# A change to a kernel

A Trainium2 kernel in Tile. Each change is traced through the code before it is run; then its result is given, and at the end why.

## The inputs

From the reference program:

~~~python
D_MODEL = 1024
BATCH = 1
SEQ = 512
DEPTH = 1
N_META = 16
D_FF = 2816
D_CONV = 512
CONV_WIDTH = 31
D_SSM = 512
SSM_GROUP = 16
N_SSM_GROUPS = D_SSM // SSM_GROUP
SSM_STATE = 64
N_BRANCHES = 2
D_IN = 2 * D_CONV + D_SSM + N_BRANCHES * D_MODEL
DT_MIN = 1e-3
DT_MAX = 1e-1
EPS = 1e-6
kernel_name = "hybrid_meta_conformer_conv_s5_gated_macaron"
~~~

The reference program's inputs, by name, type and shape:

~~~text
x: float32 [1, 512, 1024]
meta_tokens: float32 [16, 1024]
ffn1_norm: float32 [1, 1024]
ffn1_w1: float32 [1, 1024, 2816]
ffn1_w3: float32 [1, 1024, 2816]
ffn1_w2: float32 [1, 2816, 1024]
mix_norm: float32 [1, 1024]
w_in: float32 [1, 1024, 3584]
b_gate: float32 [1, 2048]
conv_dw: float32 [1, 31, 512]
conv_dw_b: float32 [1, 512]
conv_ln_g: float32 [1, 512]
conv_ln_b: float32 [1, 512]
conv_proj: float32 [1, 512, 1024]
ssm_lam_re: float32 [1, 32, 64]
ssm_lam_im: float32 [1, 32, 64]
ssm_log_dt: float32 [1, 32]
ssm_b_re: float32 [1, 32, 64, 16]
ssm_b_im: float32 [1, 32, 64, 16]
ssm_c_re: float32 [1, 32, 16, 64]
ssm_c_im: float32 [1, 32, 16, 64]
ssm_d: float32 [1, 512]
ssm_w_v: float32 [1, 512, 1024]
ssm_w_g: float32 [1, 512, 1024]
w_out: float32 [1, 1024, 1024]
ffn2_norm: float32 [1, 1024]
ffn2_w1: float32 [1, 1024, 2816]
ffn2_w3: float32 [1, 1024, 2816]
ffn2_w2: float32 [1, 2816, 1024]
final_norm: float32 [1024]
~~~

## The kernel

This version passes the check below.

~~~python
import math
from contextlib import ExitStack
import concourse.bass as bass
import concourse.tile as tile
from concourse import mybir
from concourse.masks import make_identity
from concourse._compat import with_exitstack
F32 = mybir.dt.float32
F32R = mybir.dt.float32r
I32 = mybir.dt.int32
AF = mybir.ActivationFunctionType
ALU = mybir.AluOpType
P = 128
NMETA = 16
S = 512
L = S + NMETA
D = 1024
KD = D // P
FF = 2816
CHUNKS = (8, 8, 6)
DC = 512
KC = DC // P
CW = 31
G = 32
H = 16
T = 8
C = L // T
CM = NMETA // T
CX = C - CM
HALF = L // 2
EPS = 1e-6
MAGIC = float(1.5 * 2 ** 23)
@with_exitstack
def tile_hybrid_block(
    ctx: ExitStack, tc: tile.TileContext,
    x, meta_tokens, ffn1_norm, ffn1_w1, ffn1_w3, ffn1_w2, mix_norm, w_in, b_gate,
    conv_dw, conv_dw_b, conv_ln_g, conv_ln_b, conv_proj,
    lam_re, lam_im, log_dt, b_re, b_im, c_re, c_im, d_skip, w_v, w_g, w_out,
    ffn2_norm, ffn2_w1, ffn2_w3, ffn2_w2, final_norm, out,
):
    nc = tc.nc
    x, out = x[0], out[0]
    (ffn1_norm, ffn1_w1, ffn1_w3, ffn1_w2, mix_norm, w_in, b_gate, conv_dw, conv_dw_b,
     conv_ln_g, conv_ln_b, conv_proj, lam_re, lam_im, log_dt, b_re, b_im, c_re, c_im, d_skip,
     w_v, w_g, w_out, ffn2_norm, ffn2_w1, ffn2_w3, ffn2_w2) = (
        a[0] for a in (ffn1_norm, ffn1_w1, ffn1_w3, ffn1_w2, mix_norm, w_in, b_gate, conv_dw,
                       conv_dw_b, conv_ln_g, conv_ln_b, conv_proj, lam_re, lam_im, log_dt,
                       b_re, b_im, c_re, c_im, d_skip, w_v, w_g, w_out, ffn2_norm, ffn2_w1,
                       ffn2_w3, ffn2_w2))
    V, A, PL = nc.vector, nc.scalar, nc.gpsimd
    cst = ctx.enter_context(tc.tile_pool(name="cst", bufs=1))
    hp = ctx.enter_context(tc.tile_pool(name="hp", bufs=1))
    op = ctx.enter_context(tc.tile_pool(name="op", bufs=1))
    rawp = ctx.enter_context(tc.tile_pool(name="rawp", bufs=4))
    wsp = ctx.enter_context(tc.tile_pool(name="wsp", bufs=3))
    tp = ctx.enter_context(tc.tile_pool(name="tp", bufs=2))
    rp = ctx.enter_context(tc.tile_pool(name="rp", bufs=2))
    psp = ctx.enter_context(tc.tile_pool(name="psp", bufs=3, space=bass.MemoryType.PSUM))
    psm = ctx.enter_context(tc.tile_pool(name="psm", bufs=2, space=bass.MemoryType.PSUM))
    seq = [0]
    def nm(s):
        seq[0] += 1
        return f"{s}_{seq[0]}"
    def pair():
        return psp.tile([P, 2, 512], F32, tag="pp", name=nm("pp"))
    def bank():
        return psm.tile([P, 512], F32, tag="pm", name=nm("pm"))
    def tmp():
        return tp.tile([P, L], F32, tag="t", name=nm("t"), bufs=4)
    def tmp2(tag="m", bufs=2):
        return tp.tile([P, L], F32, tag=tag, name=nm(tag), bufs=bufs)
    ident = cst.tile([P, P], F32, name="ident")
    make_identity(nc, ident)
    ones = cst.tile([P, P], F32, name="ones")
    V.memset(ones, 1.0)
    mhalf = cst.tile([P, 1], F32, name="mhalf")
    V.memset(mhalf, -0.5)
    def cols(ap, n, name):
        t = cst.tile([P, n], F32, name=name)
        A.dma_start(t, ap.rearrange("(k p) -> p k", p=P))
        return t
    h = [hp.tile([P, T, C], F32, name=f"h{k}") for k in range(KD)]
    hv = [t.rearrange("p t c -> p (t c)") for t in h]
    xh = [op.tile([P, L], F32R, tag=f"xh{k}", name=f"xh{k}") for k in range(KD)]
    xl = [op.tile([P, L], F32R, tag=f"xl{k}", name=f"xl{k}") for k in range(KD)]
    def half2(ap):
        return ap.rearrange("p (n c) -> p n c", n=2)
    def split(hi, lo, src):
        A.copy(hi, src)
        V.tensor_tensor(lo, src, hi.bitcast(F32), op=ALU.subtract)
    def load_w(ap, nk, ncol=P):
        raw = rawp.tile([P, 8 * P], F32, tag="raw", name=nm("raw"))
        n = nk * ncol
        nc.sync.dma_start(raw[:, :n].rearrange("p (k c) -> p k c", k=nk),
                          ap.rearrange("(k p) c -> p k c", p=P))
        hi = wsp.tile([P, 8 * P], F32R, tag="whi", name=nm("whi"))
        lo = wsp.tile([P, 8 * P], F32R, tag="wlo", name=nm("wlo"))
        split(hi[:, :n], lo[:, :n], raw[:, :n])
        return (hi[:, :n].rearrange("p (k c) -> p k c", k=nk),
                lo[:, :n].rearrange("p (k c) -> p k c", k=nk))
    def mm3(outs, w, mov, nk, off=0):
        wh, wl = w
        for k in range(nk):
            for j, (a, lo) in enumerate(((wh, 0), (wl, 0), (wh, 1))):
                for n, o in enumerate(outs):
                    nc.tensor.matmul(o, a[:, k, off:off + P], mov(k, n, lo),
                                     start=(k == 0 and j == 0), stop=(k == nk - 1 and j == 2))
    def operand(k, src, gcol, n):
        dh, dl = xh[k][:, :n], xl[k][:, :n]
        if len(src.shape) == 3:
            dh = dh.rearrange("p (t c) -> p t c", t=T)
            dl = dl.rearrange("p (t c) -> p t c", t=T)
        A.activation(dh, src, AF.Copy, scale=gcol)
        V.scalar_tensor_tensor(dl, src, gcol, dh.bitcast(F32), op0=ALU.mult, op1=ALU.subtract)
    class SumSq:
        def __init__(self, n):
            self.n, self.acc = n, None
        def add(self, src):
            n = self.n
            sq = tmp2("sqa", 1) if self.acc is None else tmp2("sq")
            o = sq[:, :n]
            if len(src.shape) == 3:
                o = o.rearrange("p (t c) -> p t c", t=T)
            A.activation(o, src, AF.Square)
            if self.acc is None:
                self.acc = sq
            else:
                PL.tensor_tensor(self.acc[:, :n], self.acc[:, :n], sq[:, :n], op=ALU.add)
        def rstd(self, n_mean):
            n = self.n
            nb = -(-n // P)
            ps = bank()
            rc = cst.tile([P, 2, 8], F32, tag="rc", name=nm("rc"), bufs=2)
            if n % P:
                V.memset(rc[:, 0, nb - 1:nb], 1.0)
            for b in range(nb):
                w = min(P, n - b * P)
                nc.tensor.matmul(ps[:w, b:b + 1], self.acc[:, b * P:b * P + w], ones[:, 0:1],
                                 start=True, stop=True)
                if b == n // P - 1:
                    V.tensor_scalar(rc[:, 0, :b + 1], ps[:, :b + 1], 1.0 / n_mean, EPS,
                                    op0=ALU.mult, op1=ALU.add)
                elif w < P:
                    V.tensor_scalar(rc[:w, 0, b:b + 1], ps[:w, b:b + 1], 1.0 / n_mean, EPS,
                                    op0=ALU.mult, op1=ALU.add)
            PL.tensor_tensor(rc[:, 1, :nb], rc[:, 0, :nb], mhalf.to_broadcast([P, nb]), op=ALU.pow)
            r = rp.tile([P, L], F32, tag="r", name=nm("r"))
            for b in range(nb):
                w = min(P, n - b * P)
                if b % 4 == 0:
                    ps = bank()
                nc.tensor.matmul(ps[:, (b % 4) * P:(b % 4) * P + w],
                                 rc[:w, 1, b:b + 1].to_broadcast([w, P]), ident[:w, :w],
                                 start=True, stop=True)
                if b % 4 == 3 or b == nb - 1:
                    lo = b // 4 * 512
                    m = b * P + w - lo
                    V.tensor_copy(r[:, lo:lo + m], ps[:, :m])
            return r
    def mov528(k, n, lo):
        return (xl if lo else xh)[k][:, n * HALF:(n + 1) * HALF]
    def mov512(k, n, lo):
        return (xl if lo else xh)[k][:, :S]
    def movx(k, n, lo):
        return (xl if lo else xh)[k].rearrange("p (t c) -> p t c", t=T)[:, :, CM:]
    def ffn_up(hid, w1, w3, f, r, full, hh, hl):
        cs = slice(f * P, (f + 1) * P)
        wa = load_w(w1[:, cs], KD)
        if full:
            pa = pair()
            oa = pa[:, :, :HALF]
            mm3([pa[:, 0, :HALF], pa[:, 1, :HALF]], wa, mov528, KD)
        else:
            pa = pair()
            oa = pa[:, 0, :]
            mm3([oa], wa, mov512, KD)
        wb = load_w(w3[:, cs], KD)
        if full:
            pb = pair()
            ob = pb[:, :, :HALF]
            mm3([pb[:, 0, :HALF], pb[:, 1, :HALF]], wb, mov528, KD)
        else:
            ob = pa[:, 1, :]
            mm3([ob], wb, mov512, KD)
        n = L if full else S
        vw = half2 if full else (lambda a: a)
        t1, t2 = tmp()[:, :n], tmp()[:, :n]
        rr = vw(r[:, :n])
        V.tensor_tensor(vw(t1), oa, rr, op=ALU.mult)
        A.activation(t1, t1, AF.Silu)
        V.tensor_tensor(vw(t2), ob, rr, op=ALU.mult)
        V.tensor_tensor(t2, t2, t1, op=ALU.mult)
        a = hid.tile([P, L], F32R, tag="hh", name=nm("hh"))
        b = hid.tile([P, L], F32R, tag="hl", name=nm("hl"))
        split(a[:, :n], b[:, :n], t2)
        hh.append(a)
        hl.append(b)
    GH = G * H
    kd = tc.dram_tile([H, G * (2 * T - 1) * H], F32, name="kd")
    kdv = kd.rearrange("h (g l k) -> h g l k", g=G, l=2 * T - 1)
    bd = tc.dram_tile([P, G * P], F32, name="bd")
    cd = tc.dram_tile([P, T * GH], F32, name="cd")
    ud = tc.dram_tile([DC, L], F32, name="ud")
    yd = tc.dram_tile([DC, S], F32, name="yd")
    ucol = cst.tile([P, 2, G], F32, name="ucol")
    r8 = cst.tile([P, G], F32, name="r8")
    def prepare_ssm(prep):
        sm = {}
        def small(name):
            if name not in sm:
                sm[name] = prep.tile([P, G], F32, tag="s_" + name, name="s_" + name)
            return sm[name]
        def big(tag, name):
            return prep.tile([P, GH], F32, tag=tag, name=name)
        def g3d(t):
            return t.rearrange("p (g h) -> p g h", g=G)
        sgn = small("sgn")
        V.memset(sgn[:64, 0:1], 1.0)
        V.memset(sgn[64:, 0:1], -1.0)
        sg = sgn[:, 0:1]
        nat = prep.tile([G, 3, P], F32, name="nat")
        for j in range(2):
            cs = slice(j * 64, (j + 1) * 64)
            A.dma_start(nat[:, 0, cs], lam_re)
            A.dma_start(nat[:, 1, cs], lam_im)
        ldt = prep.tile([G, 1], F32, name="ldt")
        A.dma_start(ldt, log_dt.rearrange("(g o) -> g o", o=1))
        V.memset(nat[:, 2, :], 0.0)
        V.tensor_scalar(nat[:, 2, :], nat[:, 2, :], ldt, None, op0=ALU.add)
        ps = bank()
        for j in range(3):
            nc.tensor.transpose(ps[:, j * G:(j + 1) * G], nat[:, j, :], ident[:G, :G])
        lr, li, ld = small("lr"), small("li"), small("ld")
        for j, t in enumerate((lr, li, ld)):
            V.tensor_copy(t, ps[:, j * G:(j + 1) * G])
        def ts(o, i, a, op0, b=None, op1=None):
            if op1 is None:
                V.tensor_scalar(o, i, a, None, op0=op0)
            else:
                V.tensor_scalar(o, i, a, b, op0=op0, op1=op1)
        def tt(o, a, b, op):
            V.tensor_tensor(o, a, b, op=op)
        def stt(o, a, s, b, op0, op1):
            V.scalar_tensor_tensor(o, a, s, b, op0=op0, op1=op1)
        mul, add, sub = ALU.mult, ALU.add, ALU.subtract
        nn, rr, pw = small("nn"), small("rr"), small("pw")
        ii = prep.tile([P, G], I32, name="ii")
        def exp_parts(y, em):
            ts(y, y, -87.0, ALU.max, 88.0, ALU.min)
            ts(nn, y, 1.4426950408889634, mul, MAGIC, add)
            ts(nn, nn, MAGIC, sub)
            stt(rr, nn, -0.693359375, y, mul, add)
            stt(rr, nn, 2.12194440e-4, rr, mul, add)
            cf = [1.0 / math.factorial(k) for k in range(8, 0, -1)]
            ts(em, rr, cf[0], mul)
            for c in cf[1:]:
                stt(em, em, c, rr, add, mul)
            ts(ii, nn, 127.0, add, float(2 ** 23), mul)
            V.tensor_copy(pw, ii.bitcast(F32))
        dt, ex, em, th = small("dt"), small("ex"), small("em"), small("th")
        e1 = small("e1")
        exp_parts(ld, e1)
        stt(dt, e1, 1.0, pw, add, mul)
        xx = small("xx")
        tt(xx, lr, dt, mul)
        tt(th, li, dt, mul)
        exp_parts(xx, e1)
        stt(ex, e1, 1.0, pw, add, mul)
        tt(em, e1, pw, mul)
        stt(em, pw, -1.0, em, add, add)
        ts(nn, th, 1.0 / (2 * math.pi), mul, MAGIC, add)
        ts(nn, nn, MAGIC, sub)
        stt(th, nn, -6.28125, th, mul, add)
        stt(th, nn, -1.9350051879882812e-3, th, mul, add)
        stt(th, nn, -3.0199159819567e-7, th, mul, add)
        ts(th, th, 0.5, mul)
        ts(th, th, -1.6, ALU.max, 1.6, ALU.min)
        v2, sn, cn = small("v2"), small("sn"), small("cn")
        tt(v2, th, th, mul)
        sf = [(-1) ** k / math.factorial(2 * k + 1) for k in range(7, 0, -1)]
        ts(sn, v2, sf[0], mul)
        for c in sf[1:]:
            stt(sn, sn, c, v2, add, mul)
        stt(sn, sn, 1.0, th, add, mul)
        cf = [(-1) ** k / math.factorial(2 * k) for k in range(8, 0, -1)]
        ts(cn, v2, cf[0], mul)
        for c in cf[1:]:
            stt(cn, cn, c, v2, add, mul)
        ts(cn, cn, 1.0, add)
        cm, sy, cy = small("cm"), small("sy"), small("cy")
        tt(cm, sn, sn, mul)
        ts(cm, cm, -2.0, mul)
        stt(sy, sn, 2.0, cn, mul, mul)
        ts(cy, cm, 1.0, add)
        pr = [None] + [small(f"ar{l}") for l in range(1, T + 1)]
        pi = [None] + [small(f"ai{l}") for l in range(1, T + 1)]
        tt(pr[1], ex, cy, mul)
        tt(pi[1], ex, sy, mul)
        nr, den, fr, fi, q = small("nr"), small("den"), small("fr"), small("fi"), small("q")
        tt(nr, em, cy, mul)
        tt(nr, nr, cm, add)
        tt(den, lr, lr, mul)
        tt(q, li, li, mul)
        tt(den, den, q, add)
        V.reciprocal(den, den)
        tt(fr, nr, lr, mul)
        tt(q, pi[1], li, mul)
        tt(fr, fr, q, add)
        tt(fr, fr, den, mul)
        tt(fi, pi[1], lr, mul)
        tt(q, nr, li, mul)
        tt(fi, fi, q, sub)
        tt(fi, fi, den, mul)
        def cmul(o_r, o_i, a_r, a_i, b_r, b_i):
            tt(o_r, a_r, b_r, mul)
            tt(q, a_i, b_i, mul)
            tt(o_i, a_r, b_i, mul)
            tt(den, a_i, b_r, mul)
            tt(o_r, o_r, q, sub)
            tt(o_i, o_i, den, add)
        for l in range(2, T + 1):
            cmul(pr[l], pi[l], pr[l // 2], pi[l // 2], pr[l - l // 2], pi[l - l // 2])
        tt(r8, ex, ex, mul)
        tt(r8, r8, r8, mul)
        tt(r8, r8, r8, mul)
        ts(sy, sy, sg, mul)
        tr, ti = small("nr"), small("fr2")
        cmul(tr, ti, cy, sy, cy, sy)
        cmul(cy, sy, tr, ti, tr, ti)
        cmul(ucol[:, 0, :], ucol[:, 1, :], cy, sy, cy, sy)
        def bc(t):
            return t.unsqueeze(2).to_broadcast([P, G, H])
        pb1, pb2 = big("b1", "pb1"), big("b2", "pb2")
        bre, bim = b_re.rearrange("g p h -> p g h"), b_im.rearrange("g p h -> p g h")
        A.dma_start(g3d(pb1)[:64], bre)
        A.dma_start(g3d(pb1)[64:], bim)
        A.dma_start(g3d(pb2)[:64], bim)
        A.dma_start(g3d(pb2)[64:], bre)
        ts(pb2[:64], pb2[:64], -1.0, mul)
        t1, t2 = big("b3", "bt1"), big("b4", "bt2")
        p1, p2 = big("b5", "p1"), big("b6", "p2")
        def lin(o, s1, m1, s2, m2, op, t):
            o = o if len(o.shape) == 3 else g3d(o)
            PL.tensor_tensor(g3d(t), bc(s2), g3d(m2), op=mul)
            PL.tensor_tensor(o, bc(s1), g3d(m1), op=mul)
            PL.tensor_tensor(o, o, g3d(t), op=op)
        lin(p1, fr, pb1, fi, pb2, add, t1)
        lin(p2, fr, pb2, fi, pb1, sub, t2)
        xm = prep.tile([P, G, T, H], F32, tag="q16", name="xm")
        xg = xm.rearrange("p g l h -> p g (l h)")
        V.tensor_copy(xm[:, :, 0, :], g3d(p1))
        for l in range(1, T):
            lin(xm[:, :, l, :], pr[l], p1, pi[l], p2, add, (t1, t2)[l % 2])
        cn1, cn2 = big("b1", "cn1"), big("b2", "cn2")
        n1, n2 = (t.rearrange("p (j q) -> p j q", j=4) for t in (cn1, cn2))
        cre, cim = (a.rearrange("(j g) h p -> (g h) j p", j=4) for a in (c_re, c_im))
        A.dma_start(n1[:, :, :64], cre)
        A.dma_start(n1[:, :, 64:], cim)
        A.dma_start(n2[:, :, :64], cim)
        A.dma_start(n2[:, :, 64:], cre)
        pc1, pc2 = bank(), bank()
        for j in range(4):
            nc.tensor.transpose(pc1[:, j * P:(j + 1) * P], n1[:, j, :], ident)
            nc.tensor.transpose(pc2[:, j * P:(j + 1) * P], n2[:, j, :], ident)
        q1, q2 = big("b7", "q1"), big("b8", "q2")
        V.tensor_scalar(q1, pc1, sg, None, op0=mul)
        V.tensor_scalar(q2, pc2, -1.0, None, op0=mul)
        d0, dk = small("d0"), big("b1", "dk")
        V.memset(d0, 0.0)
        A.dma_start(d0[:H, :], d_skip.rearrange("(g h) -> h g", h=H))
        PL.tensor_tensor(g3d(dk), bc(d0), ident[:, :H].unsqueeze(1).to_broadcast([P, G, H]), op=mul)
        ps = bank()
        for g in range(G):
            nc.tensor.matmul(ps[:, g * H:(g + 1) * H], xg[:, g, :], g3d(q1)[:, g, :],
                             start=True, stop=True)
        kall = big("b3", "kall")
        V.tensor_tensor(kall, ps, dk, op=add)
        zero = big("b2", "zero")
        PL.memset(zero, 0.0)
        for l in range(T - 1):
            A.dma_start(kdv[:, :, l, :], g3d(zero)[:H])
        for l in range(T):
            A.dma_start(kdv[:, :, T - 1 + l, :], g3d(kall)[l * H:(l + 1) * H])
        for q8 in range(8):
            ps = bank()
            for g in range(4):
                nc.tensor.matmul(ps[:, g * P:(g + 1) * P], xg[:, q8 * 4 + g, :], ident,
                                 start=True, stop=True)
            stg = big(("b5", "b6")[q8 % 2], nm("bst"))
            A.copy(stg, ps)
            A.dma_start(bd[:, q8 * 4 * P:(q8 + 1) * 4 * P], stg)
        cm_ = prep.tile([P, G, T, H], F32, tag="q16", name="cmat")
        for l in range(T):
            lin(cm_[:, :, l, :], pr[l + 1], q1, pi[l + 1], q2, add, (t1, t2)[l % 2])
        A.dma_start(cd, cm_.rearrange("p g l h -> p (g l h)"))
    with ExitStack() as st:
        prep = st.enter_context(tc.tile_pool(name="prep", bufs=1))
        hid = st.enter_context(tc.tile_pool(name="hid1", bufs=9))
        xta = prep.tile([P, 4, D], F32, tag="q16", name="xta")
        xt = [xta[:, k, :] for k in range(4)]
        xv = x.rearrange("(c t) d -> t c d", t=T)
        mt = prep.tile([NMETA, D], F32, name="mt")
        for k in range(4):
            for j in range(2):
                (nc.sync if j == 0 else A).dma_start(xt[k][j * 64:(j + 1) * 64, :], xv[2 * k + j])
        A.dma_start(mt, meta_tokens)
        g1 = cols(ffn1_norm, KD, "g1")
        ss = SumSq(L)
        for k in range(KD):
            ps = pair()
            ds = slice(k * P, (k + 1) * P)
            for q in range(4):
                nc.tensor.transpose(ps[:, 0, q * P:(q + 1) * P], xt[q][:, ds], ident)
            nc.tensor.transpose(ps[:, 1, :NMETA], mt[:, ds], ident[:NMETA, :NMETA])
            V.tensor_copy(h[k][:, :, CM:], ps[:, 0, :].rearrange("p (t c) -> p t c", t=T))
            V.tensor_copy(h[k][:, :, :CM].rearrange("p t c -> p c t"),
                          ps[:, 1, :NMETA].rearrange("p (c t) -> p c t", t=T))
            operand(k, hv[k], g1[:, k:k + 1], L)
            ss.add(hv[k])
        r = ss.rstd(D)
        g2 = cols(mix_norm, KD, "g2")
        g3 = cols(ffn2_norm, KD, "g3")
        bg = cols(b_gate, 2 * KD, "bg")
        dwb = cols(conv_dw_b, KC, "dwb")
        lng = cols(conv_ln_g, KC, "lng")
        lnb = cols(conv_ln_b, KC, "lnb")
        dwn = prep.tile([CW, DC], F32, name="dwn")
        A.dma_start(dwn, conv_dw)
        dwt = cst.tile([P, KC, CW], F32, name="dwt")
        ps = bank()
        for i in range(KC):
            nc.tensor.transpose(ps[:, i * CW:(i + 1) * CW], dwn[:, i * P:(i + 1) * P],
                                ident[:CW, :CW])
        V.tensor_copy(dwt.rearrange("p k w -> p (k w)"), ps[:, :KC * CW])
        f0 = 0
        ssn = SumSq(L)
        for ci, nf in enumerate(CHUNKS):
            hh, hl = [], []
            for f in range(f0, f0 + nf):
                ffn_up(hid, ffn1_w1, ffn1_w3, f, r, True, hh, hl)
            if ci == 0:
                prepare_ssm(prep)
            last = ci == len(CHUNKS) - 1
            for k in range(KD):
                w = load_w(ffn1_w2[f0 * P:(f0 + nf) * P, k * P:(k + 1) * P], nf)
                ps = pair()
                mm3([ps[:, 0, :HALF], ps[:, 1, :HALF]], w,
                    lambda q, n, lo: (hl if lo else hh)[q][:, n * HALF:(n + 1) * HALF], nf)
                V.scalar_tensor_tensor(half2(hv[k]), ps[:, :, :HALF], 0.5, half2(hv[k]),
                                       op0=ALU.mult, op1=ALU.add)
                if last:
                    operand(k, hv[k], g2[:, k:k + 1], L)
                    ssn.add(hv[k])
            f0 += nf
        r = ssn.rstd(D)
    with ExitStack() as st:
        mx = st.enter_context(tc.tile_pool(name="mx", bufs=1))
        sp = st.enter_context(tc.tile_pool(name="sp", bufs=2))
        rh = half2(r)
        rx = r.rearrange("p (t c) -> p t c", t=T)[:, :, CM:]
        def win(col):
            return load_w(w_in[:, col * P:(col + 1) * P], KD)
        def t8(ap):
            return ap.rearrange("p (t c) -> p t c", t=T)
        def proj(col):
            w = win(col)
            ps = pair()
            mm3([ps[:, 0, :HALF], ps[:, 1, :HALF]], w, mov528, KD)
            return ps[:, :, :HALF]
        sa, sz, ub = {}, {}, {}
        et = []
        def ssm_tables(i):
            e = mx.tile([P, 2, 8, C], F32, tag=f"e{i}", name=f"e{i}")
            cur = sp.tile([P, 2, 8], F32, tag="cur", name=nm("cur"))
            ec, es = e[:, 0], e[:, 1]
            PL.tensor_copy(cur, ucol[:, :, i * 8:(i + 1) * 8])
            PL.memset(ec[:, :, 0:1], 1.0)
            PL.memset(es[:, :, 0:1], 0.0)
            m = 1
            while m < C:
                n = min(m, C - m)
                w = sp.tile([P, 8 * 32], F32, tag="tw", name=nm("tw"), bufs=1)
                w2 = w[:, :8 * n].rearrange("p (g c) -> p g c", g=8)
                def cb(j):
                    return cur[:, j, :].unsqueeze(2).to_broadcast([P, 8, n])
                PL.tensor_tensor(ec[:, :, m:m + n], ec[:, :, :n], cb(0), op=ALU.mult)
                PL.tensor_tensor(w2, es[:, :, :n], cb(1), op=ALU.mult)
                PL.tensor_tensor(ec[:, :, m:m + n], ec[:, :, m:m + n], w2, op=ALU.subtract)
                PL.tensor_tensor(es[:, :, m:m + n], es[:, :, :n], cb(0), op=ALU.mult)
                PL.tensor_tensor(w2, ec[:, :, :n], cb(1), op=ALU.mult)
                PL.tensor_tensor(es[:, :, m:m + n], es[:, :, m:m + n], w2, op=ALU.add)
                m *= 2
                if m < C:
                    w3 = sp.tile([P, 16], F32, tag="tw3", name=nm("tw3"), bufs=1).rearrange("p (a g) -> p a g", a=2)
                    PL.tensor_tensor(w3[:, 0], cur[:, 1], cur[:, 1], op=ALU.mult)
                    PL.tensor_tensor(w3[:, 1], cur[:, 0], cur[:, 1], op=ALU.mult)
                    PL.tensor_tensor(cur[:, 0], cur[:, 0], cur[:, 0], op=ALU.mult)
                    PL.tensor_tensor(cur[:, 0], cur[:, 0], w3[:, 0], op=ALU.subtract)
                    PL.tensor_scalar(cur[:, 1], w3[:, 1], 2.0, None, op0=ALU.mult)
            et.append(e)
        def ssm_in(i):
            ps = proj(8 + i)
            u = tmp2()
            V.tensor_tensor(half2(u), ps, rh, op=ALU.mult)
            A.dma_start(ud[i * P:(i + 1) * P, :], u)
            ut = sp.tile([P, 8, C], F32, tag="u", name=nm("u"))
            for lag in range(T):
                t = T - 1 - lag
                A.dma_start(ut[lag * H:(lag + 1) * H],
                            ud[i * P:(i + 1) * P, t * C:(t + 1) * C]
                            .rearrange("(g h) c -> h g c", h=H))
            ub[i] = ut
        def swap(dst, src):
            A.dma_start(dst[:64], src[64:])
            A.dma_start(dst[64:], src[:64])
        def f2(t):
            return t.rearrange("p g c -> p (g c)")
        def ssm_state(i):
            raw = rawp.tile([P, 8 * P], F32, tag="raw", name=nm("bm"))
            nc.sync.dma_start(raw, bd[:, i * 8 * P:(i + 1) * 8 * P])
            pb = [bank(), bank()]
            for g in range(8):
                nc.tensor.matmul(pb[g // 4][:, (g % 4) * C:(g % 4 + 1) * C],
                                 raw[:, g * P:(g + 1) * P], ub[i][:, g, :], start=True, stop=True)
            a = sp.tile([P, 8, C], F32, tag="a", name=nm("a"))
            b = sp.tile([P, 8, C], F32, tag="b", name=nm("b"))
            ec, es = et[i][:, 0], et[i][:, 1]
            for j in range(2):
                A.copy(f2(a)[:, j * HALF:(j + 1) * HALF], pb[j][:, :HALF])
            swap(b, a)
            PL.tensor_tensor(a, a, ec, op=ALU.mult)
            V.tensor_tensor(b, b, es, op=ALU.mult)
            V.tensor_tensor(a, a, b, op=ALU.add)
            z = sp.tile([P, 8, C], F32, tag="a", name=nm("z"))
            for g in range(8):
                gi = i * 8 + g
                V.tensor_tensor_scan(z[:, g, :], r8[:, gi:gi + 1].to_broadcast([P, C]), a[:, g, :],
                                     0.0, op0=ALU.mult, op1=ALU.add)
            b = sp.tile([P, 8, C], F32, tag="b", name=nm("zb"))
            swap(b, z)
            s = sp.tile([P, 8, C + 1], F32, tag="s", name=nm("s"))
            PL.memset(s[:, :, 0:1], 0.0)
            PL.tensor_tensor(z, z, ec, op=ALU.mult)
            V.tensor_tensor(b, b, es, op=ALU.mult)
            V.tensor_tensor(s[:, :, 1:], z, b, op=ALU.subtract)
            sa[i] = s
        def ssm_out(i):
            tr = rawp.tile([P, 8 * P], F32, tag="raw", name=nm("tm"))
            cr = rawp.tile([P, 8 * P], F32, tag="raw", name=nm("cm"))
            for lag in range(T):
                nc.sync.dma_start(tr[lag * H:(lag + 1) * H].rearrange("p (g k) -> p g k", g=8),
                                  kdv[:, i * 8:(i + 1) * 8, lag:lag + T, :]
                                  .rearrange("h g l k -> h g (l k)"))
            nc.sync.dma_start(cr, cd[:, i * 8 * P:(i + 1) * 8 * P])
            pb = [bank(), bank()]
            for g in range(8):
                o = pb[g // 4][:, (g % 4) * CX:(g % 4 + 1) * CX]
                nc.tensor.matmul(o, tr[:, g * P:(g + 1) * P], ub[i][:, g, CM:], start=True, stop=False)
                nc.tensor.matmul(o, cr[:, g * P:(g + 1) * P], sa[i][:, g, CM:C], start=False, stop=True)
            y = tmp2()[:, :S]
            for j in range(2):
                A.activation(y[:, j * 4 * CX:(j + 1) * 4 * CX], pb[j][:, :4 * CX],
                             AF.Gelu_apprx_tanh)
            y3 = y.rearrange("p (g c) -> p g c", g=8)
            for t in range(T):
                A.dma_start(yd[i * P:(i + 1) * P, t * CX:(t + 1) * CX]
                            .rearrange("(g h) c -> h g c", h=H), y3[t * H:(t + 1) * H])
            yf = tmp2()[:, :S]
            nc.sync.dma_start(yf, yd[i * P:(i + 1) * P, :])
            yy = mx.tile([P, 2, 8 * C], F32R, tag=f"e{i}", name=f"yy{i}")
            yh, yl = yy[:, 0, :S], yy[:, 1, :S]
            split(yh, yl, yf)
            return yh, yl
        zt, acc = {}, {}
        def conv_in(i):
            pv, pg = proj(i), proj(KC + i)
            z = mx.tile([P, 2 * T - 1, C + 2], F32, tag=f"z{i}", name=f"z{i}")
            PL.memset(z[:, :, 0:2], 0.0)
            PL.memset(z[:, :T - 1, 2:3], 0.0)
            a, b = tmp(), tmp()
            V.tensor_tensor(half2(a), pg, rh, op=ALU.mult)
            A.activation(a, a, AF.Sigmoid)
            V.tensor_tensor(half2(b), pv, rh, op=ALU.mult)
            V.tensor_tensor(z[:, T - 1:, 2:], t8(a), t8(b), op=ALU.mult)
            PL.tensor_copy(z[:, :T - 1, 3:], z[:, T:, 2:C + 1])
            zt[i] = z
            acc[i] = mx.tile([P, S], F32, tag=f"acc{i}", name=f"acc{i}")
        def tap(i, j):
            q, m = divmod(j, T)
            src = zt[i][:, T - 1 - m:2 * T - 1 - m, 4 - q:4 - q + CX]
            w = dwt[:, i, CW - 1 - j:CW - j]
            o = t8(acc[i])
            if j == 0:
                A.activation(o, src, AF.Identity, bias=dwb[:, i:i + 1], scale=w)
            elif i == KC - 1:
                p = sp.tile([P, S], F32, tag="tp3", name=nm("tp3"), bufs=1)
                A.activation(t8(p), src, AF.Copy, scale=w)
                PL.tensor_tensor(acc[i], acc[i], p, op=ALU.add)
            else:
                V.scalar_tensor_tensor(o, src, w, o, op0=ALU.mult, op1=ALU.add)
        taps = [(i, j) for i in range(KC - 1) for j in range(CW)]
        taps3 = [(KC - 1, j) for j in range(CW)]
        def some_taps(n):
            for _ in range(min(n, len(taps))):
                tap(*taps.pop(0))
            for _ in range(min((n + 2) // 3, len(taps3))):
                tap(*taps3.pop(0))
        gate = {}
        def gates(u):
            ps = pair()
            for j in range(2):
                w = win(12 + u + j)
                mm3([ps[:, j, :]], w, movx, KD)
                gt = mx.tile([P, S], F32, tag=f"g{u + j}", name=f"g{u + j}")
                V.tensor_tensor(t8(gt), t8(ps[:, j, :]), rx, op=ALU.mult)
                A.activation(gt, gt, AF.Sigmoid, bias=bg[:, u + j:u + j + 1])
                gate[u + j] = gt
        yhl = {}
        for i in range(4):
            ssm_tables(i)
        for i in range(2):
            ssm_in(i)
        conv_in(0)
        ssm_state(0)
        ssm_in(2)
        conv_in(1)
        ssm_state(1)
        yhl[0] = ssm_out(0)
        ssm_in(3)
        conv_in(2)
        ssm_state(2)
        yhl[1] = ssm_out(1)
        conv_in(3)
        ssm_state(3)
        yhl[2] = ssm_out(2)
        gates(0)
        some_taps(8)
        yhl[3] = ssm_out(3)
        for u in range(2, 16, 2):
            gates(u)
            some_taps(8)
        def w512(w, d):
            return load_w(w[:, d * P:(d + 2) * P], KC, 2 * P)
        for d in range(0, KD, 2):
            wv_, wg_ = w512(w_v, d), w512(w_g, d)
            for j in range(2):
                ps = pair()
                my = lambda k, n, lo: yhl[k][lo]
                mm3([ps[:, 0, :]], wg_, my, KC, j * P)
                mm3([ps[:, 1, :]], wv_, my, KC, j * P)
                a = tmp()[:, :S]
                A.activation(a, ps[:, 0, :], AF.Sigmoid)
                V.tensor_tensor(a, ps[:, 1, :], a, op=ALU.mult)
                gt = gate[KD + d + j]
                PL.tensor_tensor(gt, gt, a, op=ALU.mult)
                some_taps(6)
        some_taps(len(taps) * 3 + 100)
        sm_ = tmp2()[:, :S]
        V.tensor_tensor(sm_, acc[0], acc[1], op=ALU.add)
        V.tensor_tensor(sm_, sm_, acc[2], op=ALU.add)
        V.tensor_tensor(sm_, sm_, acc[3], op=ALU.add)
        ps = bank()
        nc.tensor.matmul(ps, ones, sm_, start=True, stop=True)
        mean = tmp2()[:, :S]
        A.mul(mean, ps, 1.0 / DC)
        sq = SumSq(S)
        for i in range(KC):
            V.tensor_tensor(acc[i], acc[i], mean, op=ALU.subtract)
            sq.add(acc[i])
        rc = sq.rstd(DC)[:, :S]
        chl = {}
        for i in range(KC):
            V.tensor_tensor(acc[i], acc[i], rc, op=ALU.mult)
            A.activation(acc[i], acc[i], AF.Silu, bias=lnb[:, i:i + 1], scale=lng[:, i:i + 1])
            zz = mx.tile([P, 2, S], F32R, tag=f"z{i}", name=f"zz{i}")
            split(zz[:, 0, :], zz[:, 1, :], acc[i])
            chl[i] = zz
        mh = {}
        for d in range(0, KD, 2):
            wc_ = w512(conv_proj, d)
            ps = pair()
            for j in range(2):
                mm3([ps[:, j, :]], wc_, lambda k, n, lo: chl[k][:, lo, :], KC, j * P)
                a = tmp()[:, :S]
                V.tensor_tensor(a, ps[:, j, :], gate[d + j], op=ALU.mult)
                PL.tensor_tensor(a, a, gate[KD + d + j], op=ALU.add)
                m0 = mx.tile([P, S], F32R, tag=f"g{d + j}", name=f"mh{d + j}")
                m1 = mx.tile([P, S], F32R, tag=f"g{KD + d + j}", name=f"ml{d + j}")
                split(m0, m1, a)
                mh[d + j] = (m0, m1)
        ssn = SumSq(S)
        for d in range(KD):
            w = load_w(w_out[:, d * P:(d + 1) * P], KD)
            ps = pair()
            mm3([ps[:, 0, :]], w, lambda k, n, lo: mh[k][lo], KD)
            V.tensor_tensor(h[d][:, :, CM:], h[d][:, :, CM:], t8(ps[:, 0, :]), op=ALU.add)
            operand(d, h[d][:, :, CM:], g3[:, d:d + 1], S)
            ssn.add(h[d][:, :, CM:])
        r = ssn.rstd(D)
    with ExitStack() as st:
        fin = st.enter_context(tc.tile_pool(name="fin", bufs=1))
        hid = st.enter_context(tc.tile_pool(name="hid2", bufs=8))
        id2 = fin.tile([P, P], F32, name="id2")
        V.tensor_scalar(id2, ident, 2.0, None, op0=ALU.mult)
        gfb = fin.tile([P, D], F32, name="gfb")
        A.dma_start(gfb, final_norm.rearrange("(o d) -> o d", o=1).broadcast_to([P, D]))
        f0 = 0
        hd = {}
        for ci, nf in enumerate(CHUNKS):
            hh, hl = [], []
            for f in range(f0, f0 + nf):
                ffn_up(hid, ffn2_w1, ffn2_w3, f, r, False, hh, hl)
            if ci == len(CHUNKS) - 1:
                break
            for k in range(0, KD, 2):
                ps = pair()
                for j in range(2):
                    w = load_w(ffn2_w2[f0 * P:(f0 + nf) * P, (k + j) * P:(k + j + 1) * P], nf)
                    mm3([ps[:, j, :]], w, lambda q, n, lo: (hl if lo else hh)[q][:, :S], nf)
                    if ci == 0:
                        hx = fin.tile([P, S], F32, name=f"hx{k + j}")
                        hd[k + j] = hx
                        V.scalar_tensor_tensor(t8(hx), t8(ps[:, j, :]), 0.5, h[k + j][:, :, CM:],
                                               op0=ALU.mult, op1=ALU.add)
                    else:
                        hx = hd[k + j]
                        V.scalar_tensor_tensor(hx, ps[:, j, :], 0.5, hx, op0=ALU.mult, op1=ALU.add)
            f0 += nf
        wts = []
        for q in range(nf):
            raw = rawp.tile([P, 8 * P], F32, tag="raw", name=nm("raw"))
            nc.sync.dma_start(raw, ffn2_w2[(f0 + q) * P:(f0 + q + 1) * P, :])
            if q < 3:
                a = fin.tile([P, D], F32R, name=f"fh{q}")
                b = fin.tile([P, D], F32R, name=f"fl{q}")
            else:
                a = wsp.tile([P, 8 * P], F32R, tag="whi", name=nm("whi"))
                b = wsp.tile([P, 8 * P], F32R, tag="wlo", name=nm("wlo"))
            split(a, b, raw)
            wts.append((a, b))
        ov = out.rearrange("(c t) d -> t c d", t=T)
        for m in range(4):
            ps = pair()
            for j in range(2):
                for q in range(4):
                    k = 4 * j + q
                    nc.tensor.matmul(ps[:, j, q * P:(q + 1) * P], hd[k][:, m * P:(m + 1) * P], id2,
                                     start=(q == 0), stop=False)
            for q in range(nf):
                tk = slice(m * P, (m + 1) * P)
                for jj, (a, b) in enumerate(((hh[q], 0), (hh[q], 1), (hl[q], 0))):
                    for j in range(2):
                        nc.tensor.matmul(ps[:, j, :], a[:, tk], wts[q][b][:, j * 512:(j + 1) * 512],
                                         start=False, stop=(q == nf - 1 and jj == 2))
            ssq = fin.tile([P, 2], F32, tag="ssq", name=nm("ssq"), bufs=2)
            rs = fin.tile([P, 2], F32, tag="rs", name=nm("rs"), bufs=2)
            jk = tmp()[:, :S]
            for j in range(2):
                A.activation(jk, ps[:, j, :], AF.Square, accum_out=ssq[:, j:j + 1])
            V.tensor_tensor(rs[:, 0:1], ssq[:, 0:1], ssq[:, 1:2], op=ALU.add)
            V.tensor_scalar(rs[:, 0:1], rs[:, 0:1], 1.0 / D, 4 * EPS, op0=ALU.mult, op1=ALU.add)
            PL.tensor_tensor(rs[:, 1:2], rs[:, 0:1], mhalf, op=ALU.pow)
            o = rawp.tile([P, 8 * P], F32, tag="raw", name=nm("o"))
            for j in range(2):
                V.scalar_tensor_tensor(o[:, j * 512:(j + 1) * 512], ps[:, j, :], rs[:, 1:2],
                                       gfb[:, j * 512:(j + 1) * 512], op0=ALU.mult, op1=ALU.mult)
            for j in range(2):
                (nc.sync if j == 0 else A).dma_start(ov[2 * m + j], o[j * 64:(j + 1) * 64, :])
_INS = ["x", "meta_tokens", "ffn1_norm", "ffn1_w1", "ffn1_w3", "ffn1_w2", "mix_norm", "w_in",
        "b_gate", "conv_dw", "conv_dw_b", "conv_ln_g", "conv_ln_b", "conv_proj", "ssm_lam_re",
        "ssm_lam_im", "ssm_log_dt", "ssm_b_re", "ssm_b_im", "ssm_c_re", "ssm_c_im", "ssm_d",
        "ssm_w_v", "ssm_w_g", "w_out", "ffn2_norm", "ffn2_w1", "ffn2_w3", "ffn2_w2", "final_norm"]
def kernel(**inputs):
    import numpy as _np
    import concourse.bacc as _bacc
    import concourse.tile as _tile
    from concourse import mybir as _mybir
    from concourse.bass_utils import run_bass_kernel_spmd as _run
    nc = _bacc.Bacc("TRN2", target_bir_lowering=False, num_devices=1)
    arrays, args = {}, []
    for name in _INS:
        a = _np.ascontiguousarray(inputs[name])
        arrays[f"in_{name}_dram"] = a
        args.append(nc.dram_tensor(f"in_{name}_dram", a.shape, _mybir.dt.from_np(a.dtype), kind="ExternalInput").ap())
    args.append(nc.dram_tensor("out_0_dram", (1, S, D), _mybir.dt.float32, kind="ExternalOutput").ap())
    with _tile.TileContext(nc, schedule_with_timeline_sim=True) as tc:
        tile_hybrid_block(tc, *args)
    r = _run(nc, [arrays], core_ids=[0])
    return r.results[0]["out_0_dram"]
~~~

## The check

Each version is built for the chip and then run in the instruction-level simulator with its race detector on. The run must end, and the outputs must be finite and agree with the reference within bounds. A version can fail by a data race, a semaphore race, a deadlock, NaN or inf, wrong values, a read of memory that it has not written, or a refusal by the build. The simulator fills memory that was never written with NaN and refuses most reads of bytes that still belong to an earlier tile. Tile gives a tile its slot at its first write; tiles of one tag take their slots in the order in which the code first writes them, while other ready work may be reordered; a deadlock over slots is found when the kernel is built.

## Change 1, to the kernel above

~~~diff
--- before.py
+++ after.py
@@ -52,9 +52,9 @@
     hp = ctx.enter_context(tc.tile_pool(name="hp", bufs=1))
     op = ctx.enter_context(tc.tile_pool(name="op", bufs=1))
     rawp = ctx.enter_context(tc.tile_pool(name="rawp", bufs=4))
-    wsp = ctx.enter_context(tc.tile_pool(name="wsp", bufs=3))
+    wsp = ctx.enter_context(tc.tile_pool(name="wsp", bufs=4))
     tp = ctx.enter_context(tc.tile_pool(name="tp", bufs=2))
-    rp = ctx.enter_context(tc.tile_pool(name="rp", bufs=2))
+    rp = ctx.enter_context(tc.tile_pool(name="rp", bufs=1))
     psp = ctx.enter_context(tc.tile_pool(name="psp", bufs=3, space=bass.MemoryType.PSUM))
     psm = ctx.enter_context(tc.tile_pool(name="psm", bufs=2, space=bass.MemoryType.PSUM))
     seq = [0]
@@ -163,9 +163,9 @@
         return (xl if lo else xh)[k][:, :S]
     def movx(k, n, lo):
         return (xl if lo else xh)[k].rearrange("p (t c) -> p t c", t=T)[:, :, CM:]
-    def ffn_up(hid, w1, w3, f, r, full, hh, hl):
+    def ffn_up(hid, w1, w3, f, r, full, hh, hl, pre=None):
         cs = slice(f * P, (f + 1) * P)
-        wa = load_w(w1[:, cs], KD)
+        wa = pre[0] if pre else load_w(w1[:, cs], KD)
         if full:
             pa = pair()
             oa = pa[:, :, :HALF]
@@ -174,7 +174,7 @@
             pa = pair()
             oa = pa[:, 0, :]
             mm3([oa], wa, mov512, KD)
-        wb = load_w(w3[:, cs], KD)
+        wb = pre[1] if pre else load_w(w3[:, cs], KD)
         if full:
             pb = pair()
             ob = pb[:, :, :HALF]
@@ -369,26 +369,30 @@
         V.memset(d0, 0.0)
         A.dma_start(d0[:H, :], d_skip.rearrange("(g h) -> h g", h=H))
         PL.tensor_tensor(g3d(dk), bc(d0), ident[:, :H].unsqueeze(1).to_broadcast([P, G, H]), op=mul)
-        ps = bank()
-        for g in range(G):
-            nc.tensor.matmul(ps[:, g * H:(g + 1) * H], xg[:, g, :], g3d(q1)[:, g, :],
-                             start=True, stop=True)
         kall = big("b3", "kall")
-        V.tensor_tensor(kall, ps, dk, op=add)
+        iq = []
+        for j in range(2):
+            t = prep.tile([P, 3, P + H], F32, name=f"iq{j}")
+            PL.tensor_copy(t[:, :, :P], ident.unsqueeze(1).to_broadcast([P, 3, P]))
+            iq.append(t)
+        for g0 in range(0, G, 3):
+            n = min(3, G - g0)
+            ps = bank()[:, :3 * (P + H)].rearrange("p (g q) -> p g q", g=3)
+            t = iq[g0 // 3 % 2]
+            PL.tensor_copy(t[:, :n, P:], g3d(q1)[:, g0:g0 + n, :])
+            for g in range(n):
+                nc.tensor.matmul(ps[:, g, :], xg[:, g0 + g, :], t[:, g, :], start=True, stop=True)
+            V.tensor_tensor(g3d(kall)[:, g0:g0 + n, :], ps[:, :n, P:], g3d(dk)[:, g0:g0 + n, :],
+                            op=add)
+            stg = big(("b5", "b6")[g0 // 3 % 2], nm("bst"))[:, :n * P]
+            A.copy(stg.rearrange("p (g q) -> p g q", g=n), ps[:, :n, :P])
+            A.dma_start(bd[:, g0 * P:(g0 + n) * P], stg)
         zero = big("b2", "zero")
         PL.memset(zero, 0.0)
         for l in range(T - 1):
             A.dma_start(kdv[:, :, l, :], g3d(zero)[:H])
         for l in range(T):
             A.dma_start(kdv[:, :, T - 1 + l, :], g3d(kall)[l * H:(l + 1) * H])
-        for q8 in range(8):
-            ps = bank()
-            for g in range(4):
-                nc.tensor.matmul(ps[:, g * P:(g + 1) * P], xg[:, q8 * 4 + g, :], ident,
-                                 start=True, stop=True)
-            stg = big(("b5", "b6")[q8 % 2], nm("bst"))
-            A.copy(stg, ps)
-            A.dma_start(bd[:, q8 * 4 * P:(q8 + 1) * 4 * P], stg)
         cm_ = prep.tile([P, G, T, H], F32, tag="q16", name="cmat")
         for l in range(T):
             lin(cm_[:, :, l, :], pr[l + 1], q1, pi[l + 1], q2, add, (t1, t2)[l % 2])
@@ -396,28 +400,31 @@
     with ExitStack() as st:
         prep = st.enter_context(tc.tile_pool(name="prep", bufs=1))
         hid = st.enter_context(tc.tile_pool(name="hid1", bufs=9))
+        g1 = cols(ffn1_norm, KD, "g1")
+        mt = prep.tile([NMETA, D], F32, name="mt")
+        A.dma_start(mt, meta_tokens)
+        warm = cst.tile([P, 1], F32, name="warm")
+        A.activation(warm, mhalf, AF.Silu)
         xta = prep.tile([P, 4, D], F32, tag="q16", name="xta")
-        xt = [xta[:, k, :] for k in range(4)]
         xv = x.rearrange("(c t) d -> t c d", t=T)
-        mt = prep.tile([NMETA, D], F32, name="mt")
-        for k in range(4):
-            for j in range(2):
-                (nc.sync if j == 0 else A).dma_start(xt[k][j * 64:(j + 1) * 64, :], xv[2 * k + j])
-        A.dma_start(mt, meta_tokens)
-        g1 = cols(ffn1_norm, KD, "g1")
+        first = None
+        for hf in range(2):
+            cs = slice(hf * 512, (hf + 1) * 512)
+            for k in range(4):
+                for j in range(2):
+                    (nc.sync if j == 0 else A).dma_start(xta[j * 64:(j + 1) * 64, k, cs],
+                                                         xv[2 * k + j][:, cs])
         ss = SumSq(L)
         for k in range(KD):
             ps = pair()
             ds = slice(k * P, (k + 1) * P)
             for q in range(4):
-                nc.tensor.transpose(ps[:, 0, q * P:(q + 1) * P], xt[q][:, ds], ident)
+                nc.tensor.transpose(ps[:, 0, q * P:(q + 1) * P], xta[:, q, ds], ident)
             nc.tensor.transpose(ps[:, 1, :NMETA], mt[:, ds], ident[:NMETA, :NMETA])
             V.tensor_copy(h[k][:, :, CM:], ps[:, 0, :].rearrange("p (t c) -> p t c", t=T))
             V.tensor_copy(h[k][:, :, :CM].rearrange("p t c -> p c t"),
                           ps[:, 1, :NMETA].rearrange("p (c t) -> p c t", t=T))
             operand(k, hv[k], g1[:, k:k + 1], L)
-            ss.add(hv[k])
-        r = ss.rstd(D)
         g2 = cols(mix_norm, KD, "g2")
         g3 = cols(ffn2_norm, KD, "g3")
         bg = cols(b_gate, 2 * KD, "bg")
@@ -432,12 +439,16 @@
             nc.tensor.transpose(ps[:, i * CW:(i + 1) * CW], dwn[:, i * P:(i + 1) * P],
                                 ident[:CW, :CW])
         V.tensor_copy(dwt.rearrange("p k w -> p (k w)"), ps[:, :KC * CW])
+        up = [load_w(w[:, :P], KD) for w in (ffn1_w1, ffn1_w3)]
+        for k in range(KD):
+            ss.add(hv[k])
+        r = ss.rstd(D)
         f0 = 0
         ssn = SumSq(L)
         for ci, nf in enumerate(CHUNKS):
             hh, hl = [], []
             for f in range(f0, f0 + nf):
-                ffn_up(hid, ffn1_w1, ffn1_w3, f, r, True, hh, hl)
+                ffn_up(hid, ffn1_w1, ffn1_w3, f, r, True, hh, hl, up if f == 0 else None)
             if ci == 0:
                 prepare_ssm(prep)
             last = ci == len(CHUNKS) - 1
@@ -605,21 +616,27 @@
                 tap(*taps.pop(0))
             for _ in range(min((n + 2) // 3, len(taps3))):
                 tap(*taps3.pop(0))
-        gate = {}
-        def gates(u):
+        def gates(us, tags):
             ps = pair()
-            for j in range(2):
-                w = win(12 + u + j)
+            res = []
+            for j, u in enumerate(us):
+                w = win(12 + u)
                 mm3([ps[:, j, :]], w, movx, KD)
-                gt = mx.tile([P, S], F32, tag=f"g{u + j}", name=f"g{u + j}")
+                gt = mx.tile([P, S], F32, tag=tags[j], name=nm("gate"))
                 V.tensor_tensor(t8(gt), t8(ps[:, j, :]), rx, op=ALU.mult)
-                A.activation(gt, gt, AF.Sigmoid, bias=bg[:, u + j:u + j + 1])
-                gate[u + j] = gt
+                A.activation(gt, gt, AF.Sigmoid, bias=bg[:, u:u + 1])
+                res.append(gt)
+            return res
+        def w512(w, d):
+            return load_w(w[:, d * P:(d + 2) * P], KC, 2 * P)
         yhl = {}
+        gs = []
+        def gates_s(d):
+            gs.extend(gates((KD + d, KD + d + 1), (f"gs{d}", f"gs{d + 1}")))
         for i in range(4):
             ssm_tables(i)
-        for i in range(2):
-            ssm_in(i)
+        ssm_in(0)
+        ssm_in(1)
         conv_in(0)
         ssm_state(0)
         ssm_in(2)
@@ -633,14 +650,12 @@
         conv_in(3)
         ssm_state(3)
         yhl[2] = ssm_out(2)
-        gates(0)
-        some_taps(8)
+        gates_s(0)
+        some_taps(9)
         yhl[3] = ssm_out(3)
-        for u in range(2, 16, 2):
-            gates(u)
-            some_taps(8)
-        def w512(w, d):
-            return load_w(w[:, d * P:(d + 2) * P], KC, 2 * P)
+        for d in range(2, KD, 2):
+            gates_s(d)
+            some_taps(9)
         for d in range(0, KD, 2):
             wv_, wg_ = w512(w_v, d), w512(w_g, d)
             for j in range(2):
@@ -651,9 +666,9 @@
                 a = tmp()[:, :S]
                 A.activation(a, ps[:, 0, :], AF.Sigmoid)
                 V.tensor_tensor(a, ps[:, 1, :], a, op=ALU.mult)
-                gt = gate[KD + d + j]
-                PL.tensor_tensor(gt, gt, a, op=ALU.mult)
+                PL.tensor_tensor(gs[d + j], gs[d + j], a, op=ALU.mult)
                 some_taps(6)
+        gc = gates((0, 1), ("gc0", "gc1"))
         some_taps(len(taps) * 3 + 100)
         sm_ = tmp2()[:, :S]
         V.tensor_tensor(sm_, acc[0], acc[1], op=ALU.add)
@@ -676,16 +691,19 @@
             split(zz[:, 0, :], zz[:, 1, :], acc[i])
             chl[i] = zz
         mh = {}
+        ml = [mx.tile([P, 2, 8 * C], F32R, tag=f"e{i}", name=f"ml{i}") for i in range(4)]
         for d in range(0, KD, 2):
+            if d:
+                gc = gates((d, d + 1), ("gc0", "gc1"))
             wc_ = w512(conv_proj, d)
             ps = pair()
             for j in range(2):
                 mm3([ps[:, j, :]], wc_, lambda k, n, lo: chl[k][:, lo, :], KC, j * P)
                 a = tmp()[:, :S]
-                V.tensor_tensor(a, ps[:, j, :], gate[d + j], op=ALU.mult)
-                PL.tensor_tensor(a, a, gate[KD + d + j], op=ALU.add)
-                m0 = mx.tile([P, S], F32R, tag=f"g{d + j}", name=f"mh{d + j}")
-                m1 = mx.tile([P, S], F32R, tag=f"g{KD + d + j}", name=f"ml{d + j}")
+                V.tensor_tensor(a, ps[:, j, :], gc[j], op=ALU.mult)
+                PL.tensor_tensor(a, a, gs[d + j], op=ALU.add)
+                m0 = mx.tile([P, S], F32R, tag=f"gs{d + j}", name=f"mh{d + j}")
+                m1 = ml[d // 2][:, j, :S]
                 split(m0, m1, a)
                 mh[d + j] = (m0, m1)
         ssn = SumSq(S)
@@ -746,26 +764,28 @@
                     k = 4 * j + q
                     nc.tensor.matmul(ps[:, j, q * P:(q + 1) * P], hd[k][:, m * P:(m + 1) * P], id2,
                                      start=(q == 0), stop=False)
-            for q in range(nf):
-                tk = slice(m * P, (m + 1) * P)
-                for jj, (a, b) in enumerate(((hh[q], 0), (hh[q], 1), (hl[q], 0))):
-                    for j in range(2):
+            tk = slice(m * P, (m + 1) * P)
+            for j in range(2):
+                for q in range(nf):
+                    for jj, (a, b) in enumerate(((hh[q], 0), (hh[q], 1), (hl[q], 0))):
                         nc.tensor.matmul(ps[:, j, :], a[:, tk], wts[q][b][:, j * 512:(j + 1) * 512],
                                          start=False, stop=(q == nf - 1 and jj == 2))
             ssq = fin.tile([P, 2], F32, tag="ssq", name=nm("ssq"), bufs=2)
             rs = fin.tile([P, 2], F32, tag="rs", name=nm("rs"), bufs=2)
-            jk = tmp()[:, :S]
+            o = rawp.tile([P, 8 * P], F32, tag="raw", name=nm("o"))
+            oh = [o[:, j * 512:(j + 1) * 512] for j in range(2)]
             for j in range(2):
-                A.activation(jk, ps[:, j, :], AF.Square, accum_out=ssq[:, j:j + 1])
+                A.activation(tmp()[:, :S], ps[:, j, :], AF.Square, accum_out=ssq[:, j:j + 1])
+                V.tensor_tensor(oh[j], ps[:, j, :], gfb[:, j * 512:(j + 1) * 512], op=ALU.mult)
             V.tensor_tensor(rs[:, 0:1], ssq[:, 0:1], ssq[:, 1:2], op=ALU.add)
             V.tensor_scalar(rs[:, 0:1], rs[:, 0:1], 1.0 / D, 4 * EPS, op0=ALU.mult, op1=ALU.add)
             PL.tensor_tensor(rs[:, 1:2], rs[:, 0:1], mhalf, op=ALU.pow)
-            o = rawp.tile([P, 8 * P], F32, tag="raw", name=nm("o"))
+            V.tensor_scalar(oh[0], oh[0], rs[:, 1:2], None, op0=ALU.mult)
+            A.activation(oh[1], oh[1], AF.Copy, scale=rs[:, 1:2])
             for j in range(2):
-                V.scalar_tensor_tensor(o[:, j * 512:(j + 1) * 512], ps[:, j, :], rs[:, 1:2],
-                                       gfb[:, j * 512:(j + 1) * 512], op0=ALU.mult, op1=ALU.mult)
-            for j in range(2):
-                (nc.sync if j == 0 else A).dma_start(ov[2 * m + j], o[j * 64:(j + 1) * 64, :])
+                for t in range(2):
+                    (nc.sync if t == 0 else A).dma_start(
+                        ov[2 * m + t][:, j * 512:(j + 1) * 512], oh[j][t * 64:(t + 1) * 64, :])
 _INS = ["x", "meta_tokens", "ffn1_norm", "ffn1_w1", "ffn1_w3", "ffn1_w2", "mix_norm", "w_in",
         "b_gate", "conv_dw", "conv_dw_b", "conv_ln_g", "conv_ln_b", "conv_proj", "ssm_lam_re",
         "ssm_lam_im", "ssm_log_dt", "ssm_b_re", "ssm_b_im", "ssm_c_re", "ssm_c_im", "ssm_d",
~~~

### Trace

1. Hunks in order.
- Pools: `wsp` goes from 3 to 4 bufs, `rp` from 2 to 1. Tag "r" now has one [P, 528] slot.
- `ffn_up` takes optional preloaded weight pairs `pre`.
- `prepare_ssm`: the kall matmuls and the bd matmuls merge through `iq0`/`iq1`, three groups per bank, 144 columns each.
- Prologue: x arrives in column halves, `warm` is new, sums of squares move after `up`, and g1/mt load earlier.
- Gates: `gates(us, tags)`; eight `gs` tags stay alive, and conv gates share `gc0`/`gc1`. `ml` lives in the `e{i}` tags.
- conv_proj loop: `if d: gc = gates((d, d + 1), ("gc0", "gc1"))`.
- Tail: j becomes the outer matmul loop, the gfb product precedes the rstd scale, and output DMAs are halved by column.

2. Space, first for the common pools in bytes per partition, small tiles rounded to 32: cst about 2336, hp 16896, op 33792, rawp 16384, wsp 4·2·4096 = 32768, tp 9·2112 = 19008, rp 2112. Sum 123296. The first phase adds hid1 9·2·2112 = 38016 and prep: 42 small tiles 5376, nat 1536, ldt and ii 160, eight big 16384, q16 16384, mt 4096, dwn 2048, iq 2·1728 = 3456, together 49440. Total 210752. The Trainium skill's SBUF page gives about 208 KiB usable, so about 2,000 remain. The mix phase: mx is e 16896, z 16384, acc 8192, gs and gc 10·2048 = 20480, so 61952; sp is about 20224; total about 205472. The last phase is fin about 45696 and hid2 33792, total about 202784. All three fit.

3. `up`: does it hold slots that block others? Two pairs occupy two of four whi and wlo slots. The next `load_w` after them is f=1 in `ffn_up`, which takes the remaining slots. `ffn_up` with f == 0 reads `pre[0]` and `pre[1]`; no reader is missing. For later f the argument is None. `ss.rstd` does not touch wsp. No cycle here.

4. Merged B and K matmuls. g0 = 0: n=3, `ps` uses 3·144 = 432 fp32, within a 512-column bank. Columns 0..127 of each t are ident, written by `PL.tensor_copy(t[:, :, :P], ...)`; 128..143 get q1. A middle trip, g0 = 15, uses iq1. Last, g0 = 30: n=2, reads `ps[:, :2]`, both written. Each matmul is a single start/stop group on disjoint columns, so the shared bits of the bank do not matter: nothing accumulates later. GpSimd touches only t, q1 and ident, all SBUF; PSUM is read by V and A. stg is n·128 columns, at most 384 of 512, and the DMA covers columns g0·128 to (g0+n)·128. b5/b6 held p1/p2, whose last readers are the `lin` calls for xm, written earlier. kall in b3 follows t1, but `cm_` uses `(t1, t2)` after kall has taken b3.

5. Does that last observation expose t1 to an overwritten slot? `lin(cm_...)` writes `t1` (b3, bt1) after `kall = big("b3", "kall")` is first written. In the old text the same names appear in the same order: kall was written, then `lin` with t1 ran. The change does not alter it, and how the builder treats that late write is not shown by the printed lines; that version is stated to pass.

6. Prologue. Column half 0 covers k=0..3 of the transposes and half 1 covers 4..7; both halves of all four q blocks are written, 16 DMAs of [64, 512]. `warm` is written from mhalf, which is memset earlier. `ss.add(hv[k])` later reads h before any residual add, since the adds follow in code. `first = None` is unused. These close.

7. Tag "r", one slot. Writers in code order: r1 from `ss.rstd`, r2 from `ssn.rstd(D)` at the end of the first block, rc from `sq.rstd(DC)`, r4 from the mix block's `ssn.rstd`. r1's last readers are the `ffn_up` calls of the third chunk; r2's first write comes after the w2 products that depend on them. No r1 reader lies after r2's write, so r2 gets its slot.

8. r2 to rc. In the mix block `rx = r.rearrange(...)` is a view of r2. Who reads it last? `gates` has `V.tensor_tensor(t8(gt), t8(ps[:, j, :]), rx, op=ALU.mult)`. Calls: `gates_s` for d=0..6, then `gc = gates((0, 1), ...)`, all before `rc = sq.rstd(DC)`. But the conv_proj loop calls `gates((2, 3), ...)`, `gates((4, 5), ...)` and `gates((6, 7), ...)` after it. So r2 is live until the d=6 call, and rc cannot receive its slot at `V.tensor_copy(r[:, lo:lo + m], ps[:, :m])` before that.

9. Could the later gates be scheduled ahead of rc, since their matmuls need only `movx` and weights? At d=2 the write goes to tag gc0, in pool `mx` with bufs=1. The slot is held by the d=0 gate, whose reader is `V.tensor_tensor(a, ps[:, j, :], gc[j], op=ALU.mult)`. That product takes ps from `mm3([ps[:, j, :]], wc_, lambda k, n, lo: chl[k][:, lo, :], ...)`. chl[k] is `zz`, split from `acc[i]`, which follows `V.tensor_tensor(acc[i], acc[i], rc, op=ALU.mult)`. rc is what waits. The chain is: rc needs r2 released; release needs the d=2 gate's read of rx; that same instruction needs the gc0 slot; the slot needs the d=0 product; the product needs chl; chl needs rc. A closed cycle, with no reordering able to open it.

10. In the former text all 16 gates were computed before `sq.rstd` and rp had two slots, so neither edge existed. The cycle needs both edits, and both are present.

11. Remaining places. `ml` on e0..e3 follows yy, whose last readers are the w_v/w_g matmuls, before. `mh` on tag gs{d+j}: its write `split(m0, m1, a)` follows the last read of gs[d + j]. Tail: `start=(q == 0)` stays on the hd products per bank, j=0 and j=1 are separate banks, and the chains accumulate in PE order. `oh[1]` is scaled by A with a [P, 1] SBUF scale, legal. ps is read by A and V in one bank; the Bass layer's bank tracking serialises the two engines. These give no fault.

12. Weighing. Steps 8 and 9 give a slot cycle that is certain on every schedule and is met while the kernel is being scheduled, before any simulation. Space fits in step 2, narrowly in the first phase, so a refusal for space is the lesser possibility. The forecast is a deadlock over the single "r" slot, found at build.

Verdict before the run: it deadlocks (chance of passing: 3 in 100).

### Result

The version deadlocked.

~~~text
DeadlockException: Deadlock detected!
Tile cmat_1648 (needed by I-1650, InstTensorTensor from kernel.py::345) is waiting for a slot of tag 'q16' of pool 'prep' (bufs=1); all of that tag's slots are held by xm_1480.
Tile pm_126_1551 (needed by I-1553, InstMatmult from kernel.py::384) is waiting for a slot of tag 'pm' of pool 'psm' (bufs=2); all of that tag's slots are held by pm_122_1533, pm_124_1542.
Tile kall_1528 (needed by I-1538, InstTensorTensor from kernel.py::385) is waiting for a slot of tag 'b3' of pool 'prep' (bufs=1); all of that tag's slots are held by bt1_1470.
Tile cur_449_4851 (needed by I-4852, InstTensorCopy from kernel.py::487) is waiting for a slot of tag 'cur' of pool 'sp' (bufs=2); all of that tag's slots are held by cur_421_4671, cur_435_4761.
Tile s_560_5815 (needed by I-5816, InstMemset from kernel.py::553) is waiting for a slot of tag 's' of pool 'sp' (bufs=2); all of that tag's slots are held by s_506_5318, s_530_5544.
Tile pp_496_5225 (needed by I-5226, InstMatmult from kernel.py::106) is waiting for a slot of tag 'pp' of pool 'psp' (bufs=3); all of that tag's slots are held by pp_480_5036, pp_486_5103, pp_492_5170.
If the tiles on a line above must be live at the same time, raise bufs= for their tag or give some of them another tag.
  line 806, in kernel: with _tile.TileContext(nc, schedule_with_timeline_sim=True) as tc:
~~~

## Trying a fix

Line three says that kall_1528 waits for b3, held by bt1_1470. bt1 is `t1`, still used by the `cm_` calls of `lin` at even l. Line one has cmat_1648 waiting for q16 from xm_1480, which the B/K matmuls still read. Line two has pm_126_1551 waiting for pm, held by pm_122_1533 and pm_124_1542: both banks wait for `kall`. The cycle closes. Formerly `kall` pinned one bank, while the `bd` products used the other; reading every bank into `kall` set it off. `kall` must not wait for `t1`. Adding into `dk`, already its input, costs no space. Steps 8 and 9 hold too: a second cycle lies over "r". Taking `rc` from `mx` cuts it without adding 2112 bytes to the first phase.

~~~diff
--- before.py
+++ after.py
@@ -127,5 +127,5 @@
             else:
                 PL.tensor_tensor(self.acc[:, :n], self.acc[:, :n], sq[:, :n], op=ALU.add)
-        def rstd(self, n_mean):
+        def rstd(self, n_mean, pool=rp):
             n = self.n
             nb = -(-n // P)
@@ -145,5 +145,5 @@
                                     op0=ALU.mult, op1=ALU.add)
             PL.tensor_tensor(rc[:, 1, :nb], rc[:, 0, :nb], mhalf.to_broadcast([P, nb]), op=ALU.pow)
-            r = rp.tile([P, L], F32, tag="r", name=nm("r"))
+            r = pool.tile([P, L], F32, tag="r", name=nm("r"))
             for b in range(nb):
                 w = min(P, n - b * P)
@@ -370,5 +370,5 @@
         A.dma_start(d0[:H, :], d_skip.rearrange("(g h) -> h g", h=H))
         PL.tensor_tensor(g3d(dk), bc(d0), ident[:, :H].unsqueeze(1).to_broadcast([P, G, H]), op=mul)
-        kall = big("b3", "kall")
+        kall = dk
         iq = []
         for j in range(2):
@@ -683,5 +683,5 @@
             V.tensor_tensor(acc[i], acc[i], mean, op=ALU.subtract)
             sq.add(acc[i])
-        rc = sq.rstd(DC)[:, :S]
+        rc = sq.rstd(DC, mx)[:, :S]
         chl = {}
         for i in range(KC):
~~~

Each trip adds its own columns of `dk` in place, so both banks drain, `xm` frees q16, and `cm_` proceeds. `rc` no longer needs the slot that `rx` holds, and the last `r` follows every gate. The mix phase rises from about 205472 to 207584 bytes, below about 212,800; the first phase is unchanged but narrow. A further fault hidden behind the early deadlock is the main risk, and none is apparent in the remaining tag orders. Chance of passing: 87 in 100.

The patched version passed the check.

The run confirms that the patched version builds and passes the simulator; it was not run on a chip. The two mends were made together, so neither hunk is proven alone, and no run isolates the cycle over "r". The forecast's 207584 should be 207616, since `cst` is 32 above step 2's figure. The patch cures the fault and keeps the change; it gives up 2112 bytes of mix-phase space.

## Why change 1 failed

The rule: a tile frees its slot only after all its accessors, later ones in the code included. It comes from Tile's release, which depends on every accessor. Before the change, only one bank waited for the add into `kall`. The q8 matmuls turned over the other, so `xm` could be released, `cm_` written and `t1` freed. `dk` in `b1` waits for no later instruction, so the edge is gone.

On a chip. The build stops while the instructions are being ordered, so no program exists and nothing reaches a chip.

The trace in hindsight. The outcome was forecast by a cause that the message does not show. Step 12 named "a deadlock over the single "r" slot"; no waiting line names that tag. Steps 7 to 9 follow from the code.

Step 5 met the deciding lines and closed them: "The change does not alter it" is false, since every bank now waits for `kall`, formerly one. It also rested on the earlier version passing. Step 4, "after kall has taken b3": `kall` never got it. Step 5, "kall was written, then `lin` with t1 ran", holds only as code order: in the passing kernel `kall` could take `b3` only after those `lin` calls. Step 11, "the Bass layer's bank tracking": it is Tile that orders the accesses of two engines to one bank.

Step 2, "cst about 2336": 2368 with `warm`, so the first phase is 210784 with about 2,000 left; the common sum and the other two totals are 32 short for the same reason.

To carry over. When a change makes the release of every slot of one tag wait for the first write of a tile of another tag, check whether that tag's earlier tile has a use later in the code, and whether that use waits, directly or through another slot, on work that needs the first tag's slots.
